# A change to a kernel

A Trainium2 kernel in Tile. Each change is traced through the code before it is run; then its result is given, and at the end why.

## The inputs

From the reference program:

~~~python
D_MODEL = 1024
BATCH = 1
SEQ = 1024
DEPTH = 1
CHUNK = 64
Q_BLOCK = 128
NORM_EPS = 1e-6
MLA_HEADS = 8
MLA_Q_RANK = 384
MLA_KV_RANK = 256
MLA_NOPE = 64
MLA_ROPE = 32
MLA_QK_DIM = MLA_NOPE + MLA_ROPE
MLA_V = 64
ROPE_THETA = 10000.0
FOX_HEADS = 8
FOX_HEAD_DIM = 64
FOX_WIDTH = FOX_HEADS * FOX_HEAD_DIM
SSM_HEADS = 16
SSM_HEAD_DIM = 64
SSM_INNER = SSM_HEADS * SSM_HEAD_DIM
SSM_GROUPS = 2
SSM_STATE = 128
SSM_CONV = 4
SSM_XBC = SSM_INNER + 2 * SSM_GROUPS * SSM_STATE
D_FF = 2816
FFN_CONV = 3
N_BRANCH = 3
MLA_OUT = MLA_HEADS * MLA_V
MLA_IN = MLA_Q_RANK + MLA_KV_RANK + MLA_ROPE
FOX_IN = 3 * FOX_WIDTH + FOX_HEADS
SSM_IN = SSM_INNER + SSM_XBC + SSM_HEADS
GATE_IN = N_BRANCH * D_MODEL
D_IN = MLA_IN + FOX_IN + SSM_IN + GATE_IN
kernel_name = "hybrid_mla_fox_ssd_gated_block"
~~~

The reference program's inputs, by name, type and shape:

~~~text
x: float32 [1, 1024, 1024]
positions: int32 [1, 1024]
norm_mix_g: float32 [1, 1024]
w_in: float32 [1, 1024, 7864]
b_gate: float32 [1, 3072]
mla_q_norm_g: float32 [1, 384]
mla_w_uq: float32 [1, 384, 768]
mla_kv_norm_g: float32 [1, 256]
mla_w_ukv: float32 [1, 256, 1024]
mla_q_gain: float32 [1, 96]
mla_k_gain: float32 [1, 96]
fox_q_gain: float32 [1, 64]
fox_k_gain: float32 [1, 64]
fox_b_f: float32 [1, 8]
ssm_conv_w: float32 [1, 4, 1536]
ssm_conv_b: float32 [1, 1536]
ssm_dt_bias: float32 [1, 16]
ssm_A_log: float32 [1, 16]
ssm_D: float32 [1, 16]
ssm_norm_g: float32 [1, 1024]
w_br_mla: float32 [1, 512, 1024]
w_br_fox: float32 [1, 512, 1024]
w_br_ssm: float32 [1, 1024, 1024]
w_out: float32 [1, 1024, 1024]
norm_ffn_g: float32 [1, 1024]
ffn_w_up: float32 [1, 1024, 5632]
ffn_conv_w: float32 [1, 3, 5632]
ffn_conv_b: float32 [1, 5632]
ffn_w_down: float32 [1, 2816, 1024]
~~~

## The kernel

This version passes the check below. Parts that the changes do not touch are left out, as marked.

~~~python
import math
from contextlib import ExitStack
import numpy as np
import concourse.bass as bass
import concourse.tile as tile
from concourse import mybir
from concourse.masks import make_identity
from concourse._compat import with_exitstack
F32 = mybir.dt.float32
F32R = mybir.dt.float32r
BF16 = mybir.dt.bfloat16
I32 = mybir.dt.int32
# ... lines 13 to 17 left out
P = 128
D = 1024
S = 1024
NT = S // P
# ... lines 22 to 29 left out
NFH = NFF // 2
# ... lines 31 to 33 left out
def block_kernel(ctx: ExitStack, tc: tile.TileContext, x, positions, norm_mix_g, w_in, b_gate,
# ... lines 35 to 57 left out
    q_h, k_h = (scratch([8, 104, S], n) for n in ("q_h", "k_h"))
    q_l, k_l = (scratch([8, 96, S], n) for n in ("q_l", "k_l"))
    fq_h, fk_l = (scratch([8, 64, S], n) for n in ("fq_h", "fk_l"))
    fq_l, fk_h = (scratch([8, 68, S], n) for n in ("fq_l", "fk_h"))
    v_d = scratch([S, 8, P], "v_d")
    fv_d = scratch([S, 8, P], "fv_d")
    z_d = scratch([S, D], "z_d")
    xbc_d = scratch([12, P, S], "xbc_d")
    g_d = [scratch([NK, P, S], f"g_d{b}") for b in range(3)]
    att_d = [scratch([512, S], f"att_d{b}") for b in range(2)]
    cum_d = scratch([P, P], "cum_d")
    ys_d = scratch([NK, P, S], "ys_d")
    x2_d = scratch([NT, P, D], "x2_d")
    act_d = scratch([NFF, P, S], "act_d")
# ... lines 72 to 79 left out
    G.affine_select(out=tri, in_=ones, compare_op=ALU.is_ge, fill=0.0, base=0,
                    pattern=[[1, P]], channel_multiplier=-1)
    strict = const([P, P], F32, "strict")
    G.affine_select(out=strict, in_=ones, compare_op=ALU.is_gt, fill=0.0, base=0,
# ... lines 84 to 86 left out
    G.affine_select(out=mfox, in_=mfox, compare_op=ALU.is_ge, fill=NEG, base=0,
# ... lines 88 to 104 left out
    def split(h, l, src, he=None, le=None):
        he = he or A
        le = le or V
        i = A.activation(h, src, AF.Copy) if he is A else he.tensor_copy(h, src)
# ... lines 109 to 199 left out
    def rope_tables(rp):
# ... lines 201 to 229 left out
        def reduced(n, c):
            k = rround(n, c / TWO_PI)
            r = None
            for pc, p2 in zip(parts(c), CP):
                d = radd(rts(n, pc, 0.0), rts(k, -p2, 0.0))
                r = d if r is None else radd(r, d)
# ... lines 236 to 255 left out
        yield
# ... lines 257 to 259 left out
    def columns(rp):
# ... lines 261 to 278 left out
        yield
# ... lines 280 to 285 left out
        for dst, srcs in ((pc_f1, (ffn_conv_w[:, 0, :], ffn_conv_w[:, 1, :])),
# ... lines 287 to 290 left out
            yield
# ... lines 292 to 307 left out
    with ExitStack() as p0:
# ... lines 309 to 414 left out
        def latent(t):
            for k0, k1 in ((0, 3), (3, 5)):
                pt = tps()
                for k in range(k0, k1):
                    T.transpose(pt[:, k - k0, :], cns[t][:, k * P:(k + 1) * P], ident)
                A.activation(ch[t][:, k0:k1, :], pt[:, 0:k1 - k0, :], AF.Copy)
                V.tensor_sub(cl[t][:, k0:k1, :], pt[:, 0:k1 - k0, :], f32(ch[t][:, k0:k1, :]))
        def part(p, n, wh, wl, t, k0, k1):
            th, tl = tok(hnh, t), tok(hnl, t)
            for k in range(k0, k1):
# ... lines 425 to 427 left out
        def wsteps(pcs):
# ... lines 429 to 432 left out
            for hl, src in pcs:
# ... lines 434 to 436 left out
                if len(raws) > 6:
                    yield
                    one()
            while raws:
                yield
                one()
        def q_mm(t, qn, tag="mm", between=None):
# ... lines 444 to 448 left out
            if between is not None:
# ... lines 450 to 455 left out
        def queries(t, between=None):
            p1s[t] = acc("cq")
            part(p1s[t], 384, w1h, w1l, t, 0, 6)
            if between is not None:
# ... lines 460 to 521 left out
    with ExitStack() as pm:
        fvp = pm.enter_context(TP("fvp", 1))
        mp = pm.enter_context(TP("mp", 2))
# ... lines 525 to 583 left out
        def heads_out(t, src, col, dsts):
            for g in range(2):
# ... lines 586 to 593 left out
                for dst, st in zip(dsts, (sh, sl)):
                    SY.dma_start(dst[4 * g:4 * g + 4, 0:96, t * P:(t + 1) * P].rearrange("h d s -> d h s"), f32(st))
# ... lines 596 to 603 left out
        def pieces(h, l, srcs, shape):
            raws = []
            for i, (hs, ls, src) in enumerate(srcs):
# ... lines 607 to 609 left out
                if i > 0:
                    yield
                    split_here(*raws.pop(0))
            yield
# ... lines 614 to 624 left out
        def values():
            nonlocal step
            i = next(fxv)
            if i == NT:
                for _ in step:
                    pass
                vcols.append(v2)
            fox_values(i)
            next(step, None)
        def first_heads():
            heads_k(0)
            values()
            heads_q(0)
        for t in range(NT):
# ... lines 639 to 648 left out
            if t == 1 or t > 2:
                values()
# ... lines 651 to 655 left out
            if t < 3:
                values()
            if t > 1:
                heads_k(t - 1)
                values()
# ... lines 661 to 666 left out
        units = 0
        def fx_bank():
            return acc("fx", "mv" if units % 3 == 2 else "mm")
        def fx_part(p, t, k0, k1, wh, wl):
            th, tl = tok(hnh, t), tok(hnl, t)
            for k in range(k0, k1):
# ... lines 673 to 675 left out
        for t in range(6):
# ... lines 677 to 680 left out
            units = t
            fx_head.append(fx_bank())
            fx_part(fx_head[t], t, 0, 4, lambda k: w0[0][:, k, :], lambda k: w0[1][:, k, :])
        units = 0
    pmla.close()
    pfl = ctx.enter_context(ExitStack())
    fpl = pfl.enter_context(TP("fill", 2, side="right"))
# ... lines 688 to 691 left out
        w_first.append([fpl.tile([P, 2, 512], F32R, name=uid(n_), tag=n_) for n_ in ("wh", "wl")])
# ... lines 693 to 705 left out
    yv, yn, e, rec, s_, s2, q_, mn = (ft(n) for n in ("yv", "yn", "e", "rec", "s_", "s2", "q_", "mn"))
# ... lines 707 to 711 left out
    V.tensor_mul(s_, e, rec)
    V.tensor_mul(s2, s_, s_)
# ... lines 714 to 716 left out
    V.scalar_tensor_tensor(out=q_, in0=q_, scalar=1.0, in1=s_, op0=ALU.add, op1=ALU.mult)
# ... lines 718 to 724 left out
    def gate_sums():
# ... lines 726 to 728 left out
        yield
# ... lines 730 to 737 left out
        Fh, Fl = (fp.tile([8, S], F32R, name=n, tag=n) for n in ("Fh", "Fl"))
        yield
# ... lines 740 to 746 left out
        for r in range(4):
            for dst, c in ((fq_l, neg), (fk_h, ones[0:8, :])):
                if (dst is fq_l) == (r < 2):
# ... lines 750 to 753 left out
        for dst, half, value in ((q_h, 0, NEG), (k_h, 1, 1.0)):
            rows_ = fp.tile([8, NT, 2, 64], F32, name=uid("mrow"), tag="mrow")
            G.memset(rows_, 0.0)
            G.affine_select(out=rows_[:, :, half, :], in_=rows_[:, :, half, :], compare_op=ALU.not_equal,
                            fill=value, base=0, pattern=[[-1, NT], [0, 64]], channel_multiplier=1)
            pin(SY.dma_start(dst[:, 96:104, :].rearrange("h r s -> r h s"),
                             rows_.rearrange("r t a s -> r (t a s)").unsqueeze(1).to_broadcast([8, 8, S])))
# ... lines 761 to 766 left out
        yield
# ... lines 768 to 777 left out
        yield
# ... lines 779 to 781 left out
        yield
# ... lines 783 to 788 left out
    def down_flush():
        while down_stores:
            down_stores.pop(0)()
    def down_sums(tiles):
# ... lines 793 to 802 left out
        for c, s_ in ((0, s12), (2, s34)):
            down_stores.append(lambda c=c, s_=s_: tc.keep_in_program_order(
                SY.dma_start(wsum_d[k, :, c:c + 2, :], s_)))
    with ExitStack() as px:
# ... lines 807 to 839 left out
        def qk_pair(ps, ss):
# ... lines 841 to 844 left out
            for i, p in enumerate(ps):
# ... lines 846 to 848 left out
                yield qn
        def qk_out(qn, which, t):
# ... lines 851 to 858 left out
            for dst, st in zip(((fq_h, fq_l), (fk_h, fk_l))[which], (sh, sl)):
                dv_ = dst.rearrange("(a b) d s -> b d a s", b=2)
                for b in range(2):
                    SY.dma_start(dv_[b, 0:64, :, t * P:(t + 1) * P], f32(st[64 * b:64 * b + 64, :, :]))
# ... lines 863 to 867 left out
        for n, (which, c0) in enumerate(chunks):
            wh, wl = getter(w, n, 0), getter(w, n, 1)
            w = []
            for t in range(NT):
                if units in DOWN_FOX:
                    down_sums([fpl.tile([P, 2, 512], F32, name=uid("ws"), tag="t4", bufs=4) for _ in range(4)])
                elif units == DOWN_FOX[-1] + 3:
# ... lines 875 to 879 left out
                p = fx_head[t] if units < 6 else fx_bank()
                fx_part(p, t, 4 if units < 6 else 0, NK, wh, wl)
                units += 1
# ... lines 883 to 895 left out
                if units >= 8:
# ... lines 897 to 905 left out
    def load_w(pool, src, nk=NK, behind=None):
# ... lines 907 to 911 left out
        if behind is not None:
# ... lines 913 to 922 left out
    def run_until(us):
        while queue:
            h = min(queue, key=lambda e: e[0])
            if h[0] > us:
                return
            queue.remove(h)
            h[2]()
    def force(h):
        if h is not None and any(e is h for e in queue):
            run_until(h[0])
    class Ring:
        def __init__(self, pool, shape, dt, tag, bufs):
            self.a = (pool, shape, dt, tag, bufs)
            self.last = []
        def get(self):
            pool, shape, dt, tag, bufs = self.a
            if len(self.last) >= bufs:
                force(self.last[-bufs][0])
            self.last.append([None])
            return pool.tile(shape, dt, name=uid(tag), tag=tag, bufs=bufs), self.last[-1]
    f_t4 = Ring(fpl, [P, S], F32, "t4", 4)
    f_wr, f_wh, f_wl = (Ring(fpl, [P, NK, P], d, n, 2) for n, d in (("wr", F32), ("wh", F32R), ("wl", F32R)))
    f_ps = [Ring(psf, [P, 512], F32, "mm", 1)]
# ... lines 946 to 959 left out
    def conv_done(j, u, ul, t0):
# ... lines 961 to 975 left out
        for d in (1, 2, 3):
            for c0, c1 in ((512, S), (d, 512)):
                step(2.0, tap(d, c0, c1))
        for c0, c1 in ((0, 512), (512, S)):
            step(1.6, lambda c0=c0, c1=c1: pin(A.activation(u[:, c0:c1], a[:, c0:c1], AF.Tanh)))
        step(1.1, out(0, 512))
        al[0] = step(1.0, out(512, S))
        ul[0] = step(0.0, lambda: SY.dma_start(xbc_d[j], u))
    gate_behind = [None]
    def gate_tanh(o, i, b):
        t = A.activation(o, i, AF.Tanh, bias=b, scale=0.5)
        if gate_behind[0] is not None:
            behind_(t, gate_behind[0])
    def all_fill():
        conv = [("c", j, C_XBC + j * P) for j in range(12)]
        gates = [(b, j, C_G + b * D + j * P) for b in (1, 0, 2) for j in range(NK)]
        blocks = [e for n in range(12) for e in (conv[n], gates[n])] + gates[12:]
        nxt = fill_load(blocks[0][2], True)
        for n, (kind, j, c0) in enumerate(blocks):
            wh, wl, rl = nxt
            if n + 1 < len(blocks):
                nxt = fill_load(blocks[n + 1][2], n == 0)
            force(rl[0])
            u, ul = f_t4.get()
            for half in range(2):
                f_half[0] += 1
                ps, pl = f_ps[f_half[0] % len(f_ps)].get()
                hs = slice(512 * half, 512 * half + 512)
                for k in range(NK):
                    for i, (a, b) in enumerate(((wh, hnh), (wh, hnl), (wl, hnh))):
                        T.matmul(ps, a[:, k, :], b[half][:, k, :], start=(k == 0 and i == 0),
                                 stop=(k == NK - 1 and i == 2))
                    if (k + 1) % grain[0] == 0 and k < NK - 1:
                        yield 0.65 * grain[0]
                if kind == "c":
                    fn = lambda ps=ps, hs=hs, u=u: A.activation(u[:, hs], ps, AF.Copy)
                else:
                    fn = lambda ps=ps, hs=hs, u=u, r=8 * kind + j: gate_tanh(u[:, hs], ps, pc_g[:, r:r + 1])
                wait = 50.0 if n == len(blocks) - 1 and half == 1 else 0.0
                pl[0] = later(wait + 1.4, fn)
                if half == 1:
                    if kind == "c":
                        conv_done(j, u, ul, 2.2)
                    else:
                        ul[0] = later(wait + 2.0, lambda u=u, g=g_d[kind][j]: SY.dma_start(g, u))
                t_h = clk[0]
                yield 0.65 * grain[0]
                for _ in range(4):
                    if len(f_ps) == 1 and clk[0] - t_h < 1.5 + 0.65 * grain[0]:
                        yield 0.0
    grain = [2]
    fill = all_fill()
    owed = [0.0]
    def advance(gen):
        c = next(gen, None)
        if c is not None:
            clk[0] += c
            run_until(clk[0])
        return c
    held, tp_next = [], []
    def flush():
        while held:
            held.pop(0)()
    def prog(e):
        return e[3] + (1.0 - e[3]) * e[2] / e[1]
    def merge(streams, fill_us):
        st = [[e[0], max(e[1], 0.01), 0.0, e[2] if len(e) > 2 else 0.0] for e in streams]
        owed[0] += fill_us
        if owed[0] > 0.65:
            st.append([fill, owed[0], 0.0, 0.0])
        while st:
            s_ = min(st, key=prog)
            if s_[0] is fill and s_[2] >= s_[1] - 0.65:
                owed[0] -= s_[2]
                st.remove(s_)
                continue
            if held:
                v = [e for e in st if e[0] in tp_next]
                if v and prog(v[0]) <= prog(s_) + 0.15:
                    s_ = v[0]
                else:
                    flush()
            c = advance(s_[0])
            if c == 0.0:
                rest = [e for e in st if e is not s_ and not (e[0] is fill and e[2] >= e[1] - 0.65)]
                if rest:
                    s_ = min(rest, key=prog)
                    c = advance(s_[0])
            if c is None:
# ... lines 1065 to 1070 stand in the diff
        o = Head()
        o.br, o.h = br, h
        if (8 * br + h) % 2 == 0:
            t = [e[:, i, :] for e in (w0p.tile([P, 2, S], F32R, name=uid(n), tag=n) for n in ("w0h", "w0l"))
                 for i in range(2)]
        else:
            t = [pool.tile([P, S], F32R, name=uid(n), tag=n, bufs=1) for n in ("qk0", "qk1", "qk2", "qk3")]
        if br == 0:
            parts = ((0, 0, k_h), (1, 0, k_l), (2, 0, q_h), (3, 0, q_l))
            kh, kl, qh, ql = (e[0:96] for e in t)
            o.passes = ((t[2][0:104], t[0][0:104]), (qh, kl), (ql, kh))
        else:
            parts = ((0, 0, fk_h), (1, 0, fk_h[:, 0:64, :]), (1, 64, fk_l), (2, 0, fq_h), (2, 64, fq_h), (3, 0, fq_l))
            o.passes = ((t[2], t[1]), (t[3][0:68], t[0][0:68]))
        for i, r, src in parts:
            n = src.shape[1]
            SY.dma_start(f32(t[i][r:r + n, :]), src[h])
        return o
    def load_values(pool, o):
        o.vv = pool.tile([P, NT, P], F32R, name=uid("vv"), tag="vv")
        SY.dma_start(f32(o.vv), (v_d, fv_d)[o.br].rearrange("(t p) h c -> p t h c", p=P)[:, :, o.h, :])
    def row_chunks(i):
        n = i + 1
        if n <= 4:
            return [(0, n * P)]
        c = (n + 1) // 2 if n < 8 else 4
        return [(0, c * P), (c * P, n * P)]
    def score_row(o, i, pn):
        flush()
        n = i + 1
        chunks = row_chunks(i)
        p_, _ = a_pm.get()
        nmx, _ = a_nmx.get()
        rs, rl = a_rs.get()
        qs = slice(i * P, i * P + P)
        ps, pl = a_s.get()
        z = 512 - chunks[0][1] if len(chunks) == 2 else 0
        row = ps[:, z:z + n * P]
        for ci, (a, b) in enumerate(chunks):
            w = max(b - a, 256)
            last = ci == len(chunks) - 1
            for i_, (q_, k_) in enumerate(o.passes):
                T.matmul(ps[:, z + a:z + a + w], q_[:, qs], k_[:, a:a + w], start=i_ == 0,
                         stop=(o.br == 0 or not last) and i_ == len(o.passes) - 1)
            c = len(o.passes) * w / 2400
            if not last:
                yield c
        pn.append((p_, rl))
        def finish(t0=0.0):
            if o.br == 1:
                T.matmul(row[:, n * P - P:n * P], identb, mfox, start=False, stop=True)
            later(t0 + 0.15, lambda: V.reduce_max(nmx[:, 0:1], row, axis=AX, negate=True))
            t1 = t0 + 0.4 + 0.135 * n
            pl[0] = later(t1, lambda: A.activation(p_[:, 0:n * P], row, AF.Exp, bias=nmx[:, 0:1],
                                                   accum_out=rs[:, 0:1]))
            def norm():
                V.reciprocal(rs[:, 1:2], rs[:, 0:1])
                G.tensor_scalar(p_[:, 0:n * P], p_[:, 0:n * P], rs[:, 1:2], 0.0, op0=ALU.mult, op1=ALU.add)
            rl[0] = later(t1 + 0.6 + 0.11 * n, norm)
        if o.br == 0:
            finish(c)
            yield c
        else:
            held.append(finish)
            yield c + 0.05
    def scores(o, jp, pn):
        for i in (2 * jp, 2 * jp + 1):
            yield from score_row(o, i, pn)
    def values(o, jp, pn, me):
        po = o_acc[:, jp % 2, :]
        def pv(kp, th, tl):
            full = kp < jp
            k0, k1 = 2 * kp, 2 * kp + 1
            T.matmul(po, o.vv[:, k0, :], th[:, 0:256], start=kp == 0, stop=False)
            if full:
                T.matmul(po, o.vv[:, k1, :], th[:, 256:512], start=False, stop=False)
                T.matmul(po, o.vv[:, k1, :], tl[:, 256:512], start=False, stop=False)
            else:
                T.matmul(po[0:64, 128:256], o.vv[:, k1, 0:64], th[:, 256:384], start=False, stop=False)
                T.matmul(po[0:64, 128:256], o.vv[:, k1, 64:128], th[:, 256:384], start=False, stop=False)
                T.matmul(po[0:64, 128:256], o.vv[:, k1, 0:64], tl[:, 256:384], start=False, stop=False)
            T.matmul(po, o.vv[:, k0, :], tl[:, 0:256], start=False, stop=not full)
        def done():
            o1, l1 = a_o1.get()
            o2, l2 = a_o2.get()
            later(0.5, lambda: A.activation(o1, po[64:128, :], AF.Copy))
            t_done[0] = clk[0]
            def fin():
                V.tensor_add(o2, po[0:64, :], o1)
                SY.dma_start(att_d[o.br][o.h * 64:o.h * 64 + 64, jp * 256:jp * 256 + 256], o2)
            l1[0] = l2[0] = o_last[jp % 2] = later(0.9, fin)
        flush()
        for _, rl in pn:
            force(rl[0])
        for k0 in range(0, jp + 1, 2):
            flush()
            tp_next.clear()
            cs = 0.0
            for kp in range(k0, min(k0 + 2, jp + 1)):
                pt, pl = a_tp.get()
                off = 0
                for k in (2 * kp, 2 * kp + 1):
                    for qi in ((0, 1) if k <= 2 * jp else (1,)):
                        T.transpose(pt[:, off:off + P], pn[qi][0][:, k * P:k * P + P], ident)
                        off += P
                th, _ = a_th.get()
                tl, _ = a_tl.get()
                cs += 0.11 * off / P
                later(cs + 0.05, lambda th=th, pt=pt, off=off: A.activation(th[:, :off], pt[:, :off], AF.Copy))
# ... lines 1180 to 1191 stand in the diff
    pend = []
    o_last = [None, None]
    t_done = [0.0]
    def run_pv():
        pv, kp, th, tl, pl, jp, done = pend.pop(0)
        force(pl[0])
        if kp == 0:
            force(o_last[jp % 2])
        pv(kp, th, tl)
        if done is not None:
            done()
    def cost_s(jp, n=3):
# ... lines 1204 to 1215 stand in the diff
        a_o2 = Ring(atp, [64, 256], F32, "o2", 4)
        a_s = Ring(psp, [P, S], F32, "s", 2)
        a_tp = Ring(psp, [P, 512], F32, "tp", 2)
        o_acc = psp.tile([P, 2, 256], F32, name="o", tag="o")
# ... lines 1220 to 1248 stand in the diff
                clk[0] += 0.44
                run_until(clk[0])
            run_until(clk[0] + 3.0)
    pw0.close()
    f_ps.append(Ring(psg.enter_context(TP("psfill2", 1, space=PSUM)), [P, 512], F32, "mm", 1))
    scaled = [None]
    ys_stores = []
    pfr = ExitStack()
    frp = pfr.enter_context(TP("frp", 1, side="right"))
    with ExitStack() as ps__:
        pool = ps__.enter_context(TP("ssp", 2))
        psp = ps__.enter_context(TP("pss", 1, space=PSUM))
        Db = bcast(ssm_D[0], 16, "Db", pool)
        def load_rows(o, c):
            o.row = pool.tile([P, 16, P], F32, name=uid("row"), tag="row")
            for g in range(2):
                SY.dma_start(o.row[:, 8 * g:8 * g + 8, :],
                             cum_d[16 * c + 8 * g:16 * c + 8 * g + 8, :].partition_broadcast(P))
        def load_bc(o, c):
            o.bc = pool.tile([P, 4, P], F32, name=uid("bc"), tag="bc", bufs=3)
            SY.dma_start(o.bc, xbc_d[8:12, :, c * P:c * P + P].rearrange("j p s -> p j s"))
        def load_xs(o, c):
            o.xs, _ = f_t4.get()
            o.xs = o.xs.rearrange("p (j s) -> p j s", j=8)
            SY.dma_start(o.xs, xbc_d[0:8, :, c * P:c * P + P].rearrange("j p s -> p j s"))
        def hb(t, c, hs=slice(0, 16)):
            return t[:, c, hs].unsqueeze(2).to_broadcast([P, hs.stop - hs.start, 64])
        def ssd_a(o, c):
            if c + 1 < NT:
                load_bc(obj[c + 1], c + 1)
                load_rows(obj[c + 1], c + 1)
            xT = pool.tile([P, D], F32, name=uid("xT"), tag="xT", bufs=1)
            for g in range(2):
                pt = psp.tile([P, 512], F32, name=uid("stp"), tag="tp", bufs=2)
                for j in range(4):
                    T.transpose(pt[:, j * P:j * P + P], o.xs[:, 4 * g + j, :], ident)
                A.activation(xT[:, 512 * g:512 * g + 512], pt, AF.Copy)
                yield 0.44
            yield 0.0
            if c + 1 < NT:
                load_xs(obj[c + 1], c + 1)
            o.bT = [pool.tile([P, 2, P], F32R, name=uid(n), tag=n) for n in ("bTh", "bTl")]
            o.c_ = [pool.tile([P, 2, P], F32R, name=uid(n), tag=n) for n in ("Ch", "Cl")]
            cbm = pool.tile([P, 2, P], F32, name=uid("cbm"), tag="cbm")
            pt = psp.tile([P, 4, P], F32, name=uid("stp"), tag="tp", bufs=2)
            for g in range(2):
                T.transpose(pt[:, g, :], o.bc[:, g, :], ident)
            for g in range(2):
                T.matmul(pt[:, 2 + g, :], o.bc[:, g, :], o.bc[:, 2 + g, :], start=True, stop=True)
            split(*o.bT, pt[:, 0:2, :])
            split(*o.c_, o.bc[:, 2:4, :])
            V.tensor_mul(cbm, pt[:, 2:4, :], tri.unsqueeze(1).to_broadcast([P, 2, P]))
            xv = xT.rearrange("p (h d) -> p h d", d=64)
            o.xd = pool.tile([P, 16, 64], F32, name=uid("xd"), tag="xd")
            V.tensor_mul(o.xd, xv, hb(dt, c))
            o.xdd = [pool.tile([P, 16, 64], F32R, name=uid(n), tag=n, bufs=1) for n in ("xddh", "xddl")]
            xdd = pool.tile([P, 16, 64], F32, name=uid("xdd"), tag="xdd", bufs=1)
            if c + 1 < NT:
                G.tensor_mul(xdd, xv, hb(dend, c))
            o.y = pool.tile([P, 16, 64], F32, name=uid("y"), tag="y", bufs=3)
            G.tensor_mul(o.y, xv, Db.unsqueeze(2).to_broadcast([P, 16, 64]))
            yield 0.65
            o.E = []
            for q in range(4):
                E = pool.tile([P, 4, P], F32, name=uid("E"), tag="E", bufs=4)
                for hh in range(4):
                    h = 4 * q + hh
                    A.activation(E[:, hh, :], o.row[:, h, :], AF.Relu, scale=-1.0, bias=cumc[:, c, h:h + 1])
                A.activation(E, E, AF.Exp, scale=-1.0)
                V.tensor_mul(E, E, cbm[:, q // 2:q // 2 + 1, :].to_broadcast([P, 4, P]))
                o.E.append(E)
                if q == 1 and c + 1 < NT:
                    split(*o.xdd, xdd)
                yield 0.0
        def state3(ps, a, g, b, hs):
            for i, (a_, b_) in enumerate(((a[0], b[0]), (a[0], b[1]), (a[1], b[0]))):
                T.matmul(ps, a_[:, g, :], b_[:, hs, :], start=i == 0, stop=i == 2)
        def ssd_b(o, c, prev):
            zt, _ = f_t4.get()
            SY.dma_start(zt, z_d[c * P:c * P + P, :])
            st = lambda n: psp.tile([P, 512], F32, name=uid(n), tag="st", bufs=2)
            if c + 1 < NT:
                o.hst = pool.tile([P, 16, 64], F32, name=uid("hst"), tag="hst")
                for g in range(2):
                    hs = slice(8 * g, 8 * g + 8)
                    ps_ = st("pst")
                    state3(ps_, o.bT, g, o.xdd, hs)
                    psv = ps_.rearrange("p (h d) -> p h d", d=64)
                    if prev is None:
# ... lines 1338 to 1341 left out
                yield 1.38
            for q in range(4):
                if q % 2 == 0:
                    py = psp.tile([P, 8, 64], F32, name=uid("py"), tag="py", bufs=2)
# ... lines 1346 to 1351 left out
                yield 0.9
                if q == 1 and prev is not None:
                    for g in range(2):
                        hs = slice(8 * g, 8 * g + 8)
                        po = st("pof")
# ... lines 1357 to 1360 left out
                    yield 1.38
# ... lines 1362 to 1375 left out
        def ssd_c(o, c):
            yf = o.y.rearrange("p h d -> p (h d)")
            for g in range(2):
# ... lines 1379 to 1382 left out
                yield 0.44
                if g == 0 and c + 1 < NT:
                    yield 0.0
            ys_stores.append(SY.dma_start(ys_d[:, :, c * P:c * P + P].rearrange("j p s -> p j s"), o.yT))
        with tc.manual_schedule(engines={mybir.EngineType.PE}):
# ... lines 1388 to 1391 left out
            merge([], 6.0)
            grain[0] = 4
            for c in range(NT + 2):
                st = []
                if c < NT:
                    st.append((ssd_a(obj[c], c), 1.6))
                if 0 <= c - 2 < NT:
                    st.append((ssd_c(obj[c - 2], c - 2), *((0.88, 0.6) if c <= NT else (8.0, 0.2))))
                if 0 <= c - 1 < NT:
                    st.append((ssd_b(obj[c - 1], c - 1, obj.get(c - 2)), 6.4, 0.05))
                merge(st, FILL_SSD[c])
            for _ in range(4):
                if advance(fill) is None:
                    break
    mix.close()
    with ExitStack() as pe_:
# ... lines 1408 to 1411 left out
        merged = [mgs[j // 2].tile([P, S], F32, name=f"mg{j}", tag=f"mg{j}") for j in range(NK)]
        while advance(fill) is not None:
            pass
        mh, ml = alloc_hn()
        def ops_tile(i):
            return [mps[i // 4].tile([P, S], F32R, name=uid(n), tag=f"{n}{i}") for n in ("ah", "al")]
# ... lines 1418 to 1440 left out
        for b, wsrc, nk in ((1, w_br_fox, 4), (0, w_br_mla, 4), (2, w_br_ssm, 8)):
# ... lines 1442 to 1444 left out
            for k in range(nk):
# ... lines 1446 to 1451 left out
                else:
                    raw = fpl.tile([P, S], F32, name=uid("ar"), tag="t4", bufs=4)
# ... lines 1454 to 1469 left out
            for j in range(NK):
# ... lines 1471 to 1481 left out
                g = fpl.tile([P, S], F32, name=uid("gl"), tag="t4", bufs=4)
# ... lines 1483 to 1487 left out
                for half, k0, k1 in parts:
                    hs = slice(512 * half, 512 * half + 512)
                    for k in range(k0, k1):
# ... lines 1491 to 1551 left out
    def two_homes(t):
        flat = t.rearrange("p k s -> p (k s)")
        return [flat[:, S * h:S * h + S].rearrange("p (k c) -> p k c", k=NK) for h in range(2)]
    def halves(raw, n=NK, behind=None):
# ... lines 1556 to 1560 left out
        if behind is not None:
            behind_(i, behind)
        return h, l
    def product(ps, hl, k0, rh, rl, first=True):
        n = 0
        for k in range(4):
            h, l = hl[0][:, k0 + k, :], hl[1][:, k0 + k, :]
# ... lines 1568 to 1603 left out
    units = [(t, nh) for nh in range(2) for t in range(3)] + [(t, nh) for t in range(3, NT) for nh in range(2)]
    head = [psp.tile([P, 512], F32, name=uid("wo"), tag="up", bufs=6) for _ in range(3)]
    def wo_part(p, t, nh, k0, k1):
        th, tl = tok(mh, t), tok(ml, t)
        for k in range(k0, k1):
# ... lines 1609 to 1612 left out
    for t, nh in units:
# ... lines 1614 to 1639 left out
    def rows(t, k0):
        return [t[:, k0 + k, :] for k in range(4)]
# ... lines 1642 to 1661 left out
    def first_copy(n):
        c_ = upb.tile([P, S], F32, name=uid("cg"), tag="cg", bufs=FIRST)
# ... lines 1664 to 1704 left out
    for n, i in enumerate(pairs):
# ... lines 1706 to 1709 left out
        else:
            hA = halves(ri, behind=e5_last if n == FIRST + 1 else None)
            cg = upb.tile([P, S], F32, name=uid("cg"), tag="cg", bufs=FIRST)
# ... lines 1713 to 1752 left out
        cv = fpl.tile([P, S], F32, name=uid("cv"), tag="t4", bufs=4)
# ... lines 1754 to 1760 left out
        def fir(j, c, other=None):
            a = fpl.tile([P, S], F32, name=uid("fa"), tag="t4", bufs=4)
            f_ = A.activation(a, c, AF.Identity, bias=pc_f2[:, 44 + j:45 + j], scale=pc_f2[:, j:j + 1])
            if other is not None:
                behind_(f_, other)
            for d in (1, 2):
                w = pc_f1[:, 44 * (2 - d) + j:44 * (2 - d) + j + 1]
                V.scalar_tensor_tensor(out=a[:, d:], in0=c[:, :S - d], scalar=w, in1=a[:, d:],
# ... lines 1769 to 1771 left out
        def gate(i=i, ag=ag, cv=cv, other=None):
            av = fir(i + NFF, cv, other)
            s_i = A.activation(ag, ag, AF.Silu)
            if other is not None:
# ... lines 1776 to 1790 left out
    EARLY, LAST = 3, 3
# ... lines 1792 to 1794 left out
    def load_step(n):
        name, k = steps[n // NFH], n % NFH
        early = n < EARLY
        if early:
            h, l = (e.rearrange("p k s -> p (k s)") for e in whl())
            raw = fpl.tile([P, S], F32, name=uid("dr"), tag="wr" if n < 2 else "t4", bufs=2 if n < 2 else 4)
        else:
            h, l = (dr[0].tile([P, S], F32R, name=uid("dr"), tag=t, bufs=5) for t in ("dh", "dl"))
            raw = dr[0].tile([P, S + 512], F32, name=uid("dr"), tag="dr", bufs=5)
        x0, w0, *x1 = (raw[:, 512 * i:512 * i + 512] for i in range(2 if early else 3))
        src = raw[:, 0:S]
        if name == "P5":
            kept[k] = sp[0].tile([P, S], F32, name=uid("sk"), tag=f"sk{k}")
# ... lines 1808 to 1849 left out
    for pi, name in enumerate(steps):
# ... lines 1851 to 1856 left out
        for k in range(NFH):
# ... lines 1858 to 1865 left out
            if pi == len(steps) - 1 and NFH - LAST <= k:
                if k < NFH - 1:
                    continue
                todo = [(m, j) for m in range(4) for j in range(NFH - LAST, NFH)]
            else:
                todo = [(m, k) for m in range(4)]
            for m, j in todo:
# ... lines 1873 to 1905 left out
def kernel(**inputs):
    import concourse.bacc as _bacc
    import concourse.tile as _tile
    from concourse import mybir as _mybir
    from concourse.bass_utils import run_bass_kernel_spmd as _run
# ... lines 1911 to 1923 left out
~~~

## The check

Each version is built for the chip and then run in the instruction-level simulator with its race detector on. The run must end, and the outputs must be finite and agree with the reference within bounds. A version can fail by a data race, a semaphore race, a deadlock, NaN or inf, wrong values, a read of memory that it has not written, or a refusal by the build. The simulator fills memory that was never written with NaN and refuses most reads of bytes that still belong to an earlier tile. Tile gives a tile its slot at its first write; tiles of one tag take their slots in the order in which the code first writes them, while other ready work may be reordered; a deadlock over slots is found when the kernel is built.

## Change 1, to the kernel above

~~~diff
--- before.py
+++ after.py
@@ -1065,6 +1065,26 @@
                 st.remove(s_)
             else:
                 s_[2] += c
+    def weave(streams):
+        st = [[g, lead, per] for g, lead, per in streams]
+        while any(e[0] is not fill for e in st):
+            s_ = min(st, key=lambda e: e[1])
+            if held:
+                v = [e for e in st if e[0] in tp_next]
+                if v and v[0][1] <= s_[1] + 0.04:
+                    s_ = v[0]
+                else:
+                    flush()
+            c = advance(s_[0])
+            if c == 0.0:
+                rest = [e for e in st if e is not s_]
+                if rest:
+                    s_ = min(rest, key=lambda e: e[1])
+                    c = advance(s_[0])
+            if c is None:
+                st.remove(s_)
+            else:
+                s_[1] += c / s_[2]()
     class Head:
         pass
     def load_head(pool, br, h):
@@ -1180,12 +1200,14 @@
                 pl[0] = later(cs + 0.6, lambda th=th, tl=tl, pt=pt, off=off: V.tensor_sub(
                     tl[:, :off], pt[:, :off], f32(th[:, :off])))
                 pend.append((pv, kp, th, tl, pl, jp, done if kp == jp else None))
+            if len(pend) <= PVLAG:
+                tp_next.append(me[0])
             yield cs
             while len(pend) > PVLAG:
                 if pend[0][1] == 0 and clk[0] - t_done[0] < 1.0:
                     yield 0.0
                 run_pv()
-                if len(pend) <= PVLAG and k0 + 2 <= jp:
+                if len(pend) <= PVLAG:
                     tp_next.append(me[0])
                 yield 0.44
     PVLAG = 2
@@ -1204,12 +1226,13 @@
         return sum(n * max(b - a, 256) / 2400 for i in (2 * jp, 2 * jp + 1) for a, b in row_chunks(i)) + 0.1
     def cost_v(jp):
         return 0.88 * jp + 0.33 + 0.39
-    FILL_ATT = 1.08
+    FILL_HEAD = (13.0, 15.4)
+    LAG = 0.62
     FILL_SSD = [11.3] * 8 + [12.0, 24.5]
     with ExitStack() as pt__:
         atp = pt__.enter_context(TP("atp", 2))
         psp = pt__.enter_context(TP("psa", 1, space=PSUM))
-        a_pm = Ring(atp, [P, S], F32, "pm", 6)
+        a_pm = Ring(atp, [P, S], F32, "pm", 8)
         a_nmx, a_rs = (Ring(atp, [P, 4], F32, n, 4) for n in ("nmx", "rs"))
         a_th, a_tl = (Ring(atp, [P, 512], F32R, n, PVLAG + 2) for n in ("pth", "ptl"))
         a_o1 = Ring(atp, [64, 256], F32, "o1", 1)
@@ -1220,29 +1243,33 @@
         with tc.manual_schedule(engines={mybir.EngineType.PE}):
             names = [(br, h) for br in range(2) for h in range(8)]
             merge([], 5.0)
-            units = [(n, jp) for n in range(16) for jp in range(4)]
             heads = {0: load_head(atp, *names[0])}
             load_values(atp, heads[0])
-            done = []
-            for n in range(len(units) + 2):
-                st, share = [], 0.0
-                if n < len(units):
-                    hn_, jp = units[n]
-                    if jp == 0 and hn_ + 1 < 16:
-                        heads[hn_ + 1] = load_head(atp, *names[hn_ + 1])
-                    if jp == 3 and hn_ + 1 < 16:
-                        load_values(atp, heads[hn_ + 1])
-                    pn = []
-                    done.append((heads[hn_], jp, pn))
-                    share += cost_s(jp)
-                    st.append((scores(heads[hn_], jp, pn), cost_s(jp, len(heads[hn_].passes))))
-                if n >= 2:
-                    share += cost_v(done[n - 2][1])
-                    me = []
-                    me.append(values(*done[n - 2], me))
-                    tp_next[:] = me
-                    st.append((me[0], cost_v(done[n - 2][1])))
-                merge(st, FILL_ATT * share)
+            todo = []
+            at = [0, 0]
+            def all_scores():
+                for n in range(16):
+                    at[0] = n // 8
+                    for jp in range(4):
+                        if jp == 0 and n + 1 < 16:
+                            heads[n + 1] = load_head(atp, *names[n + 1])
+                        if jp == 3 and n + 1 < 16:
+                            load_values(atp, heads[n + 1])
+                        pn = []
+                        todo.append((heads[n], jp, pn))
+                        yield from scores(heads[n], jp, pn)
+            me = []
+            def all_values():
+                for n in range(64):
+                    at[1] = n // 32
+                    while n >= len(todo) or len(todo[n][2]) < 2:
+                        yield 0.0
+                    yield from values(*todo[n], me)
+            me.append(all_values())
+            tp_next[:] = me
+            scores_ = lambda: sum(cost_s(jp, 3 - at[0]) - 0.1 for jp in range(4))
+            values_ = lambda: sum(cost_v(jp) for jp in range(4))
+            weave([(all_scores(), 0.0, scores_), (me[0], LAG, values_), (fill, -0.6, lambda: FILL_HEAD[at[1]])])
             flush()
             while pend:
                 run_pv()
~~~

### Trace

1. Diff inventory.
 - `weave(streams)`: a new host-side interleaver on per-stream virtual clocks, using `held`, `tp_next`, `advance`, `fill`.
 - `values`: `tp_next.append(me[0])` also before `yield cs`; the `k0 + 2 <= jp` condition is dropped.
 - `FILL_ATT` becomes `FILL_HEAD = (13.0, 15.4)` and `LAG = 0.62`.
 - `a_pm`: tag "pm", [P, S] F32, 6 to 8 buffers, so +8192 bytes per partition.
 - The unit loop becomes `all_scores`, `all_values` and one `weave` call. Tags pm, vv, qk0..3, w0h/w0l, and PSUM tags s, tp, o are reached in a new order.

2. Names. `advance`, `held`, `tp_next`, `flush` and `fill` exist before `weave`. `me` is filled by `me.append(all_values())` before any advance, so `me[0]` inside `values` is valid. `units`, `done` and `share` vanish; the printed attention code after the loop uses only `flush`, `pend`, `run_pv`, `clk` and `run_until`, and `units` is reassigned at `units = [(t, nh) ...`. `todo` and `n` are closures over generators consumed in order. No undefined name.

3. Does `weave` terminate? While `all_values` yields 0.0 the branch `rest = [e for e in st if e is not s_]` advances scores or fill. Scores never wait on values, so `todo` gets its 64 entries and each `pn` its two. Fill yields at most a few zeros per half. On None the stream just advanced is the one removed, because `s_` was rebound. It terminates.

4. Can values read a row whose softmax was not emitted? The guard is `len(todo[n][2]) < 2`. In `score_row`, `pn.append((p_, rl))` and then `finish(c)` or `held.append(finish)` run with no yield between. `values` begins with `flush()`, which runs a held `finish` and sets `rl[0]`; `force(rl[0])` then emits reduce, Exp and norm. Writes are emitted before the transposes.

5. How far ahead do scores run, against 8 pm buffers? `row_chunks` widths for rows 0..7 are 256, 256, 384, 512, 640, 768, 896, 1024, sum 4736. With three passes a head costs 5.92, equal to `scores_()`: one clock unit per head. Row starts are 0, .054, .108, .189, .297, .432, .595, .784.
 Values yield 0.88·jp + 0.77 per pair against `cost_v` of 0.88·jp + 0.72: 8.36/8.16 = 1.0245 per head. The two PVs initially kept in `pend` lower the clock by .88/8.16 = .108. Head H of values therefore begins near 0.512 + 1.0245·H.

6. Last transposes within a head fall at offsets 0 (jp 0), .094 (jp 1), .513 (jp 2, second `k0` group) and .823 (jp 3, second group). pm row r reuses row r−8, the same row of the previous head. The worst lag in branch 0 is values head 7, drift .17:
 - jp 0: 0.68 against next-head row 0 at 1.0;
 - jp 1: 0.78 against row 2 at 1.108;
 - jp 2: 1.20 against row 4 at 1.297;
 - jp 3: 1.51 against row 6 at 1.784.
 The old rows are transposed in PE order first. Even a one-step slip is tolerable: row r's matmul writes tag s, not pm, and PE would block only at row r+2, whose s slot needs row r's Exp. No cycle.

7. Branch 1: two passes cost 3.947, plus 0.05 per row, so scores use 4.347/3.947 = 1.10 per head. `at[0]` switches in the advance that starts head 8. Values catch up by .077 per head; near the end they meet the guard and yield 0.0. The lag shrinks, so pm is safe there, and step 3 covers the waiting.

8. vv has 2 buffers. `load_values(n+1)` is called at scores jp 3 of head n, about n + .595. The last PVs of head n−1 come near n + .62 + .0245·n, thus later in the code. Is this a deadlock? The DMA is the tile's first write and waits for every accessor of the old vv; those PVs need only th/tl, older vv and o slots. Nothing on PE before them reads vv(n+1). Only PE is under `manual_schedule`; other ready DMAs can go past. It closes as a short wait, not a cycle.

9. q/k tiles: `load_head(n+1)` runs before scores of n and after all scores of n−1, the only readers. qk0..3 have one buffer with alternate heads on w0h/w0l, so the reader order is as before.

10. th/tl have 4 slots: `pend` is at most 2 entering a group and a group adds at most 2, so the fifth tile is written after an older PV is emitted. tp: two buffers, with `force` on the `tensor_sub`. o: `force(o_last[jp % 2])` precedes a new `kp == 0`. nmx and rs have 4; `a_s.get()` forces the Exp of row r−2 and `a_rs.get()` the norm of row r−4. All hold independently of interleave.

11. Mask matmul on a held row: `finish` issues `start=False, stop=True` into that row's own s tile. `score_row` flushes before the next row; `values` flushes before each transpose group. In `weave`, choosing values with held work leads into transposes, a PV, or a zero yield; none touches that bank. The Trainium skill's PSUM page says a first matmul clears the written bits of the whole bank on the 32-partition quadrants it writes: the last chunk starts at column 512 when there are two chunks, so no other group opens in that bank meanwhile.

12. Is xbc_d complete before the SSD part loads it? Conv blocks are even indices up to 22; at 10.4 per block the last ends at fill 239.2. `merge([], 5.0)` gives 5.2. In `weave`, fill runs −0.6 to 8.7 at 13 (121) and on to about 16.9 at 15.4 (126): about 252, against about 255 before. Conv 11's matmuls end near clock 16.05, leaving about 23 µs of `clk`, then 3 more, and `merge([], 6.0)` only if the loads come after it. The printed conv chain totals roughly 20. The margin remains, though the chain's first steps and lines 1388–1391 are left out.

13. Space: +8 KiB from pm; the total cannot be formed from the printed lines.

14. Weighing. No certain fault appears. Riskiest are the reuse of pm and vv with scores ahead; pm is closed by 8 buffers against the computed lag, vv by the first-write slot wait with no PE dependence on the new tile. Residual risks are space and the xbc_d margin. The forecast is a pass.

Verdict before the run: it passes the check (chance of passing: 77 in 100).

### Result

The version passed the check. It also gave the right result on a Trainium2 chip.

## Why change 1 passed

A near version produced NaN or inf:

~~~text
NonfiniteError: xbc_d_81 has 16384 nan elements, 25%
~~~

From that version to this one:

~~~diff
--- before.py
+++ after.py
@@ -1227,5 +1227,5 @@
     def cost_v(jp):
         return 0.88 * jp + 0.33 + 0.39
-    FILL_HEAD = (12.8, 15.0)
+    FILL_HEAD = (13.0, 15.4)
     LAG = 0.62
     FILL_SSD = [11.3] * 8 + [12.0, 24.5]
@@ -1270,5 +1270,5 @@
             scores_ = lambda: sum(cost_s(jp, 3 - at[0]) - 0.1 for jp in range(4))
             values_ = lambda: sum(cost_v(jp) for jp in range(4))
-            weave([(all_scores(), 0.0, scores_), (me[0], LAG, values_), (fill, 0.0, lambda: FILL_HEAD[at[1]])])
+            weave([(all_scores(), 0.0, scores_), (me[0], LAG, values_), (fill, -0.6, lambda: FILL_HEAD[at[1]])])
             flush()
             while pend:
~~~

The place most easily broken is the pace of `fill` in `weave`. It produces the 12 conv blocks that `conv_done` stores to `xbc_d`, and the SSD part loads them soon after attention. A load written before its store has no earlier write to wait for, so it reads unwritten DRAM.

The near message fits this. `load_bc` reads `xbc_d[8:12, :, c*P:c*P + P]`, 4·128·128 = 65536 elements; 16384 is one block of four, likely j = 11, the last conv block. The message does not name the load.

The two versions differ only in the pace and the starting clock of `fill`. Conv 11 is block index 22, so its matmuls end after 23·10.4 = 239.2 of fill time. With `(12.8, 15.0)` and a start of `0.0`, the fill reaches about 5.2 + 111.4 + 123 = 239.6 by the end of `weave`; the taps, tanh and final `SY.dma_start(xbc_d[j], u)`, queued some 20 µs later, are still unissued. With `(13.0, 15.4)` and `-0.6` it reaches about 252, leaving about 23 µs of `clk` plus the drain for that chain.

The deciding rule, that a read must follow its write in program order, comes from code and message.

The trace in hindsight. The forecast was right. Step 12 decided it: it counted 239.2 against about 252 and named the conv chain of roughly 20. One number is false: step 6 sets jp 3 against row 6 at 1.784, but by step 5's own list .784 is the start of row 7 and row 6 starts at .595, so the comparison is 1.51 against 1.595 or a little later; the order still holds, with a smaller margin. Step 12 left open the chain's first steps and the left-out lines before `merge([], 6.0)`, so whether that merge also counts as margin stayed a guess; the result settles that the store is written in time. Step 13 formed no space total; the pass shows the two further pm buffers fit. The pm and vv reuse of steps 6 and 8 also held in the run.

To carry over. When a change repaces interleaved instruction streams, add up when the slowest producer's last store is written, its delayed steps included, and compare that with the first load of those bytes in program order.
